# Moving the residual split for the MoE input from GpSimd to the Vector engine, in both layers

A Trainium2 kernel in raw Bass, reviewed for correctness before it was run.

## The reference

~~~python
import jax, jax.numpy as jnp
from jax import lax
import numpy as np
D_MODEL = 2048
BATCH = 1
SEQ = 256
DEPTH = 2
N_A_LAYERS = DEPTH // 2
N_B_LAYERS = DEPTH - N_A_LAYERS
POOL_WINDOWS = (2, 4, 8, 16)
N_POOL_GROUPS = len(POOL_WINDOWS)
POOL_GROUP_DIM = D_MODEL // N_POOL_GROUPS
HEAD_DIM = 128
N_HEADS = D_MODEL // HEAD_DIM
Q_BLOCK = 128
N_GROUPS = 4
EXPERTS_PER_GROUP = 4
N_EXPERTS = N_GROUPS * EXPERTS_PER_GROUP
TOP_K_IN_GROUP = 2
D_FF_EXPERT = D_MODEL // 4
EPS = 1e-6
kernel_name = "hybrid_pool_stickbreak_hmoe"
def rmsnorm(x, g):
    xf = x.astype(jnp.float32)
    y = xf * lax.rsqrt(jnp.mean(xf * xf, axis=-1, keepdims=True) + EPS)
    return (y * g.astype(jnp.float32)).astype(x.dtype)
def pool_mixer(x, pool_w, pool_scale):
    B, S, D = x.shape
    xf = x.reshape(B, S, N_POOL_GROUPS, POOL_GROUP_DIM).astype(jnp.float32)
    csum = jnp.cumsum(xf, axis=1)
    pos = jnp.arange(S)
    outs = []
    for gi, w in enumerate(POOL_WINDOWS):
        c = csum[:, :, gi]
        c_prev = jnp.pad(c, ((0, 0), (w, 0), (0, 0)))[:, :S]
        cnt = jnp.minimum(pos + 1, w).astype(jnp.float32)[None, :, None]
        outs.append((c - c_prev) / cnt - xf[:, :, gi])
    pooled = jnp.stack(outs, axis=2).astype(x.dtype)
    y = jnp.einsum("bsgc,gcd->bsgd", pooled, pool_w).reshape(B, S, D)
    return y * pool_scale
def head_rms(x, g):
    xf = x.astype(jnp.float32)
    y = xf * lax.rsqrt(jnp.mean(xf * xf, axis=-1, keepdims=True) + EPS)
    return (y * g.astype(jnp.float32)).astype(x.dtype)
def shared_kv(h, kv_norm, w_kv, k_norm):
    B, S, D = h.shape
    kv = rmsnorm(h, kv_norm) @ w_kv
    k, v = jnp.split(kv, 2, axis=-1)
    k = head_rms(k.reshape(B, S, N_HEADS, HEAD_DIM), k_norm)
    v = v.reshape(B, S, N_HEADS, HEAD_DIM)
    return k.transpose(0, 2, 1, 3), v.transpose(0, 2, 1, 3)
def stick_breaking(q, k, v):
    S = q.shape[2]
    scale = HEAD_DIM ** -0.5
    outs = []
    for b0 in range(0, S, Q_BLOCK):
        n_k = b0 + Q_BLOCK
        qb = q[:, :, b0:n_k]
        kb = k[:, :, :n_k]
        vb = v[:, :, :n_k]
        z = jnp.einsum("bhqd,bhkd->bhqk", qb, kb).astype(jnp.float32) * scale
        t_pos = b0 + jnp.arange(Q_BLOCK)
        s_pos = jnp.arange(n_k)
        causal = s_pos[None, :] < t_pos[:, None]
        log_keep = jnp.where(causal, jax.nn.log_sigmoid(-z), 0.0)
        after = lax.cumsum(log_keep, axis=3, reverse=True) - log_keep
        a = jnp.where(causal, jnp.exp(jax.nn.log_sigmoid(z) + after), 0.0)
        outs.append(jnp.einsum("bhqk,bhkd->bhqd", a.astype(vb.dtype), vb))
    return jnp.concatenate(outs, axis=2)
def stick_breaking_layer(x, k, v, w_q, q_norm, w_o):
    B, S, D = x.shape
    q = head_rms((x @ w_q).reshape(B, S, N_HEADS, HEAD_DIM), q_norm)
    o = stick_breaking(q.transpose(0, 2, 1, 3), k, v)
    return o.transpose(0, 2, 1, 3).reshape(B, S, D) @ w_o
def hier_moe(x, w_grp, b_grp, w_rt, b_rt, w_gate, w_up, w_down):
    B, S, D = x.shape
    T = B * S
    xt = x.reshape(T, D)
    grp_logits = (xt @ w_grp + b_grp).astype(jnp.float32)
    grp_prob = jax.nn.softmax(grp_logits, axis=-1)
    g_idx = jnp.argmax(grp_logits, axis=-1)
    g_w = jnp.take_along_axis(grp_prob, g_idx[:, None], axis=-1)
    exp_logits = (jnp.einsum("td,gde->tge", xt, w_rt) + b_rt).astype(jnp.float32)
    sel = jnp.take_along_axis(exp_logits, g_idx[:, None, None], axis=1)[:, 0]
    top_v, top_i = lax.top_k(sel, TOP_K_IN_GROUP)
    top_w = jax.nn.softmax(top_v, axis=-1) * g_w
    within = jnp.sum(jax.nn.one_hot(top_i, EXPERTS_PER_GROUP, dtype=jnp.float32)
                     * top_w[..., None], axis=1)
    gate = (jax.nn.one_hot(g_idx, N_GROUPS, dtype=jnp.float32)[:, :, None]
            * within[:, None, :]).reshape(T, N_EXPERTS).astype(x.dtype)
    h = jax.nn.silu(jnp.einsum("td,edf->tef", xt, w_gate)) * jnp.einsum("td,edf->tef", xt, w_up)
    y = jnp.einsum("tef,efd->td", h * gate[:, :, None], w_down)
    return y.reshape(B, S, D)
def setup_inputs(seed: int = 0) -> dict:
    key = jax.random.key(seed)
    ks = jax.random.split(key, 20)
    f32 = jnp.float32
    D, C, HD, F = D_MODEL, POOL_GROUP_DIM, HEAD_DIM, D_FF_EXPERT
    def nrm(k, shape, fan_in):
        return jax.random.normal(k, shape, f32) * fan_in ** -0.5
    def gain(k, shape):
        return 1.0 + 0.05 * jax.random.normal(k, shape, f32)
    return {
        "x": jax.random.normal(ks[0], (BATCH, SEQ, D), f32),
        "norm_mix": gain(ks[1], (DEPTH, D)),
        "norm_ffn": gain(ks[2], (DEPTH, D)),
        "pool_w": nrm(ks[3], (N_A_LAYERS, N_POOL_GROUPS, C, C), C),
        "pool_scale": gain(ks[4], (N_A_LAYERS, D)),
        "kv_norm": gain(ks[5], (D,)),
        "w_kv": nrm(ks[6], (D, 2 * D), D),
        "k_norm": gain(ks[7], (HD,)),
        "w_q": nrm(ks[8], (N_B_LAYERS, D, D), D),
        "q_norm": gain(ks[9], (N_B_LAYERS, HD)),
        "w_o": nrm(ks[10], (N_B_LAYERS, D, D), D),
        "moe_w_grp": nrm(ks[11], (DEPTH, D, N_GROUPS), D),
        "moe_b_grp": 0.01 * jax.random.normal(ks[12], (DEPTH, N_GROUPS), f32),
        "moe_w_rt": nrm(ks[13], (DEPTH, N_GROUPS, D, EXPERTS_PER_GROUP), D),
        "moe_b_rt": 0.01 * jax.random.normal(ks[14], (DEPTH, N_GROUPS, EXPERTS_PER_GROUP), f32),
        "moe_w_gate": nrm(ks[15], (DEPTH, N_EXPERTS, D, F), D),
        "moe_w_up": nrm(ks[16], (DEPTH, N_EXPERTS, D, F), D),
        "moe_w_down": nrm(ks[17], (DEPTH, N_EXPERTS, F, D), F),
    }
def reference(x, norm_mix, norm_ffn, pool_w, pool_scale, kv_norm, w_kv, k_norm,
              w_q, q_norm, w_o, moe_w_grp, moe_b_grp, moe_w_rt, moe_b_rt,
              moe_w_gate, moe_w_up, moe_w_down):
    h = x
    k = v = None
    for i in range(DEPTH):
        if i < N_A_LAYERS:
            h = h + pool_mixer(rmsnorm(h, norm_mix[i]), pool_w[i], pool_scale[i])
        else:
            j = i - N_A_LAYERS
            if j == 0:
                k, v = shared_kv(h, kv_norm, w_kv, k_norm)
            h = h + stick_breaking_layer(rmsnorm(h, norm_mix[i]), k, v,
                                         w_q[j], q_norm[j], w_o[j])
        h = h + hier_moe(rmsnorm(h, norm_ffn[i]), moe_w_grp[i], moe_b_grp[i],
                         moe_w_rt[i], moe_b_rt[i], moe_w_gate[i], moe_w_up[i],
                         moe_w_down[i])
    return h
_drawn_inputs = setup_inputs
def setup_inputs(seed=0):
    import zlib
    import numpy as np
    out = dict(_drawn_inputs(seed))
    spreads = {}
    factors = {'k_norm': 3.891, 'q_norm': 3.918, 'moe_b_grp': 5.177, 'moe_b_rt': 4.401}
    for name, (base, spread) in spreads.items():
        noise = np.random.default_rng([zlib.crc32(name.encode()), seed]).standard_normal(out[name].shape)
        drawn = base * np.exp(spread * noise) if base else spread * noise
        out[name] = __import__('jax').numpy.asarray(drawn.astype(out[name].dtype))
    for name, factor in factors.items():
        out[name] = (out[name] * factor).astype(out[name].dtype)
    return out
~~~

## The kernel before

This version passed the check below.

Parts that the change does not touch are left out, as marked.

~~~python
from contextlib import ExitStack
import numpy as np
import concourse.bass as bass
from concourse import mybir
F32 = mybir.dt.float32
BF16 = mybir.dt.bfloat16
I32 = mybir.dt.int32
ALU = mybir.AluOpType
ACT = mybir.ActivationFunctionType
AX_X = mybir.AxisListType.X
P = 128
SEQ = 256
D = 2048
NT = SEQ // P
KD = D // P
NG = 4
GD = D // NG
WINDOWS = (2, 4, 8, 16)
HD = 128
NH = D // HD
HG = NH // NG
EXP = 16
EPG = EXP // NG
FF = 512
KF = FF // P
CAP = 64
NPAIR = EXP // 2
NBLK = 4
BLK = D // NBLK
SLOTS = 12
PAIR_SLOTS = 2 * SLOTS
EXTRA = 5
MOE_SLOTS = NPAIR * PAIR_SLOTS - EXTRA
UNIT_BUFS = 3
EPS = 1e-6
BIG = 1e30
F32R = mybir.dt.float32r
ZC = SEQ + P
C_ID, C_TRI, C_ONE, C_NSUF, C_NONE, C_ADD = 0, 128, 256, 384, 512, 640
C_IOTA = C_ADD + ZC
C_RANK = C_IOTA + CAP
C_STACK = C_RANK + 4
C_END = C_STACK + 20
BANDS = NG * 3 * P
V_MIX, V_KV, V_Q, V_FFN, V_HEAD, V_END = 0, 16, 32, 48, 80, 82
# ... lines 46 to 66 left out
def build(nc, x, norm_mix, norm_ffn, pool_w, pool_scale, kv_norm, w_kv, k_norm, w_q, q_norm, w_o,
          w_grp, b_grp, w_rt, b_rt, w_gate, w_up, w_down, table, bands, out):
    with ExitStack() as ctx:
        def sb(name, shape, dt=F32):
            return ctx.enter_context(nc.sbuf_tensor(name, shape, dt))
        def sem(name):
            return ctx.enter_context(nc.semaphore(name))
# ... lines 74 to 93 left out
        KB = 1024
        ARENA = -(-nc.sbuf_base // 32) * 32
# ... lines 96 to 152 left out
        ps = ctx.enter_context(nc.psum_tensor("ps", [P, 8, 512], F32))
# ... lines 154 to 179 left out
        mix_done = sem("mix_done")
        resid_added = sem("resid_added")
        dve_step = sem("dve_step")
        hi_done = sem("hi_done")
        rest_done = [sem(f"rest_done{t}") for t in range(NT)]
        mid_done = [sem(f"mid_done{t}") for t in range(NT)]
        lo_done = [sem(f"lo_done{t}") for t in range(NT)]
        route_mm = sem("route_mm")
        route_act = sem("route_act")
# ... lines 189 to 223 left out
        START_MOE = [NG, NG + MOE_SLOTS + NG * SLOTS + NBLK * 4]
        START_ATT = START_MOE[0] + MOE_SLOTS
        START_O = START_ATT + NG * SLOTS
        UNIT_ATT = 2 * NG
        UNIT_O = UNIT_ATT + 2 * NG * SLOTS
        ADD_BASE = [8, 16 + 8 * NPAIR]
        ADD_O = 8 + 8 * NPAIR
        TURN_ROUTE = [8, 24]
        TURN_ATT = 16
        TILE0_ATT = NG
        TILE0_O = NG + 3 * NG
        SSQ = [2, 2 + 8, 2 + 8 + 2, 2 + 8 + 2 + 8]
        TABLES = 16 * 7
        SMALLS = 16 * 6
# ... lines 238 to 265 left out
        WARM_START, WARM_ROUTE, WARM_PICK = 56, 24, 10
        TURN_AT = 11
        WS_EXTRA = 3
        MIX_BANKS = (4, 2)
        X_BANKS = (0, 1, 2, 3, 6, 7, 0, 1)
        def in_tiles(s, t, c):
            return parts[:, s, t, c * BLK:(c + 1) * BLK].rearrange("q (j p) -> q j p", j=4)
        def rest_tiles(t):
            return rest[:, t].rearrange("q (j p) -> q j p", j=4)
        def resid_tiles(t, c):
            return resid[:, t, c * BLK:(c + 1) * BLK].rearrange("q (p j) -> q j p", j=4)
        def resid_top(t, c):
            return resid[:, t, c * BLK:(c + 1) * BLK].bitcast(BF16).rearrange("q (p j h) -> q j p h", j=4, h=2)[:, :, :, 1]
        def rest_top(t):
            return rest[:, t].bitcast(BF16).rearrange("q (j p h) -> q j p h", j=4, h=2)[:, :, :, 1]
        block = ctx.enter_context(nc.Block())
        @block.sync
        def _(sp):
# ... lines 284 to 337 left out
            sp.dma_start(vec_rows[V_HEAD:V_HEAD + 1, :], k_norm.rearrange("(a p) -> a p", a=1)).then_inc(table_loaded, 16)
            sp.dma_start(vec_rows[V_HEAD + 1:V_END, :], q_norm).then_inc(band_loaded, 16)
            sp.dma_start(const[:], table).then_inc(table_loaded, 16)
            load(0, pool_w_v[0])
            for g in range(2):
                sp.dma_start(scale_row[:, g, :], pool_scale[:, g * BLK:(g + 1) * BLK].to_broadcast([P, BLK])).then_inc(scale_loaded[g], 16)
            for l in range(2):
                sp.dma_start(route_rows[:, l, 0], w_grp[l].rearrange("(k p) g -> k (p g)", k=KD)).then_inc(route_loaded, 16)
                sp.dma_start(route_rows[:, l, 1:5], w_rt[l].rearrange("g (k p) e -> k g (p e)", k=KD)).then_inc(route_loaded, 16)
            for g in range(1, NG):
                load(g, pool_w_v[g])
            for l in range(2):
                sp.dma_start(ffn_gain[:, l, :].rearrange("p (q j) -> p q j", j=4),
                             norm_ffn[l].rearrange("(q p j) -> p q j", q=NBLK, j=4)).then_inc(smalls_loaded, 16)
                sp.dma_start(bias[:, l, 0:4], b_grp[l:l + 1, :].to_broadcast([P, 4])).then_inc(smalls_loaded, 16)
                sp.dma_start(bias[:, l, 4:20], b_rt[l:l + 1].rearrange("a g e -> a (g e)").to_broadcast([P, EXP])).then_inc(smalls_loaded, 16)
            moe(0)
            def group(g, n, i):
                for kind, src in enumerate((w_kv_v[g], w_q_v[g], w_kv_v[g + NG])):
                    for q in range(4):
                        load(n + 4 * kind + q, src[:, 4 * q:4 * q + 4, :], None, i, SLOTS)
            group(0, START_ATT, 0)
            with sp.Fori(1, NG) as g:
                group(g, START_ATT + SLOTS, g - 1)
            for b in range(NBLK):
                for q in range(4):
                    load(START_O + 4 * b + q, w_o_v[b, :, 4 * q:4 * q + 4, :])
            moe(1)
            for m in range(8):
                c, t = m // 2, m % 2
                sp.wait_ge(resid_added, ADD_BASE[1] + 8 * (NPAIR - 1) + m + 1)
                sp.dma_start(out[0, t * P:(t + 1) * P, c * BLK:(c + 1) * BLK],
                             resid[:, t, c * BLK:(c + 1) * BLK]).then_inc(stored, 16)
            sp.wait_ge(stored, 16 * 8)
        @block.gpsimd
        def _(pool):
            def inverse_rms(n):
                pool.wait_ge(ms_done, n + 1)
                nc.gpsimd.tensor_tensor(rs[:], ssq[:], half[:, 0:NT], ALU.pow).then_inc(rs_done, 1)
            def left(l, c):
                if l + c:
                    pool.wait_ge(lo_done[1], NBLK * l + c)
                    pool.wait_ge(mid_done[1], NBLK * l + c)
                pool.wait_ge(resid_added, (0, ADD_O)[l] + 2 * c + 2)
                nc.gpsimd.tensor_tensor(rest_tiles(1), resid_tiles(1, c), resid_top(1, c),
                                        ALU.subtract).then_inc(rest_done[1], 1)
            def third(l, c, t):
                pool.wait_ge(rest_done[t], NBLK * l + c + 1)
                nc.gpsimd.tensor_tensor(in_tiles(2, t, c), rest_tiles(t), rest_top(t),
                                        ALU.subtract).then_inc(lo_done[t], 1)
            def residual_parts(l):
                for c in range(NBLK - 1):
                    left(l, c)
                    third(l, c, 1)
                third(l, NBLK - 1, 0)
                inverse_rms(2 * l + 1)
                third(l, NBLK - 1, 1)
            nc.gpsimd.memset(half[:], -0.5).then_inc(pool_step, 1)
            pool.wait_ge(pool_step, 1)
            inverse_rms(0)
            for g in range(2, NG):
                pool.wait_ge(mixed_done, 2 * (g - 2) + 2)
                pool.dma_start(scale_row[:, g % 2, :], pool_scale[:, g * BLK:(g + 1) * BLK].to_broadcast([P, BLK])).then_inc(scale_loaded[g], 16)
            residual_parts(0)
            inverse_rms(2)
            hs = head_ssq[:, :, :].rearrange("p t h -> p (t h)")
            hr = head_rs[:, :, :].rearrange("p t h -> p (t h)")
            with pool.Fori(0, NG) as g:
                for kind in range(2):
                    pool.wait_ge(head_sums, 2 * g + kind + 1)
                    nc.gpsimd.tensor_tensor(hr, hs, half[:, :], ALU.pow).then_inc(head_rs_done, 1)
            residual_parts(1)
        @block.scalar
        def _(act):
            for t in range(NT):
                act.dma_start(resid[:, t, :], x[0, t * P:(t + 1) * P, :]).then_inc(x_loaded[t], 16)
            act.dma_start(band[:, :, :, :], bands.rearrange("p (g b q) -> p g b q", g=NG, b=3)).then_inc(band_loaded, 16)
            def unit(u, n, h, gain=None, used=True, i=0, per_u=0, per_n=0):
                if used:
                    act.wait_ge(unit_used, u - UNIT_BUFS + 1 + i * per_u)
                slot_in(act, n, i, per_n)
                dst = ws[:, u % UNIT_BUFS, 0]
                if gain is None:
                    nc.scalar.activation(dst, four(n)[:, 2 * h:2 * h + 2, :], ACT.Copy).then_inc(unit_hi, 1)
                else:
                    for k in range(2):
                        last = nc.scalar.activation(dst[:, k, :], four(n)[:, 2 * h + k, :], ACT.Copy,
                                                    scale=vecs[:, gain + k:gain + k + 1])
                    last.then_inc(unit_hi, 1)
            def squares_and_first(l, c):
                act.wait_ge(resid_added, (0, ADD_O)[l] + 2 * c + 2)
                for t in range(NT):
                    if c + t or l:
                        act.wait_ge(ssq_done, SSQ[2 * l] + 2 * c + t)
                    nc.scalar.activation(junk[:, :], resid[:, t, c * BLK:(c + 1) * BLK], ACT.Square,
                                         accum_out=ssq_part[:, t, c:c + 1]).then_inc(ssq_done, 1)
                for t in range(NT):
                    nc.scalar.activation(in_tiles(0, t, c), resid_top(t, c), ACT.Copy).then_inc(hi_done, 1)
            def second(l, c, t):
                act.wait_ge(rest_done[t], NBLK * l + c + 1)
                nc.scalar.activation(in_tiles(1, t, c), rest_top(t), ACT.Copy).then_inc(mid_done[t], 1)
            def moe(l):
                n0 = NPAIR * PAIR_SLOTS * l
                act.wait_ge(route_mm, 4 * l + 1)
                nc.scalar.activation(logitsT[:, :], ps[:, 6, 0:SEQ], ACT.Copy).then_inc(hidT_done, 1)
                second(l, NBLK - 1, 0)
                second(l, NBLK - 1, 1)
                act.wait_ge(route_dve, 3 * l + 1)
                nc.scalar.activation(route4[:, 0], route4[:, 0], ACT.Exp).then_inc(route_act, 1)
                act.wait_ge(route_dve, 3 * l + 2)
                nc.scalar.activation(route1[:, 3, :, 1:5], route1[:, 3, :, 1:5], ACT.Exp).then_inc(route_act, 1)
# ... lines 449 to 538 left out
            def group(g, i, first=False, last=False):
                G = g + i
# ... lines 541 to 574 left out
            def o_unit(j):
                unit(UNIT_O + j, START_O + j // 2, j % 2)
            act.wait_ge(resid_added, ADD_O)
            att_unit(0, 0)
            for b in range(8):
# ... lines 580 to 615 left out
                    o_unit(8 * c + 8)
                    o_unit(8 * c + 9)
                squares_and_first(1, c)
                if c + 1 < NBLK:
                    o_unit(8 * c + 10)
                    o_unit(8 * c + 11)
                    second(1, c, 0)
                    second(1, c, 1)
                    for j in range(8 * c + 12, 8 * c + 16):
                        o_unit(j)
            moe(1)
        @block.vector
        def _(dve):
            steps = [0]
            def step(ins):
                steps[0] += 1
                ins.then_inc(dve_step, 1)
                dve.wait_ge(dve_step, steps[0])
            def per_feature(gain, n, width):
                return gain.unsqueeze(2).to_broadcast([P, n, width])
            def unit(u, n, h, gain=None, i=0, per_u=0):
                dve.wait_ge(unit_hi, u + 1 + i * per_u)
                b = u % UNIT_BUFS
                src = four(n)[:, 2 * h:2 * h + 2, :]
                if gain is None:
                    nc.vector.tensor_tensor(ws[:, b, 1], src, ws[:, b, 0].bitcast(F32), ALU.subtract).then_inc(unit_lo, 1)
                else:
                    for k in range(2):
                        last = nc.vector.scalar_tensor_tensor(
                            out=ws[:, b, 1, k, :], in0=src[:, k, :], scalar=vecs[:, gain + k:gain + k + 1],
                            in1=ws[:, b, 0, k, :].bitcast(F32), op0=ALU.mult, op1=ALU.subtract)
                    last.then_inc(unit_lo, 1)
            def left(l, c, t):
                if l + c:
                    dve.wait_ge(lo_done[t], NBLK * l + c)
                    dve.wait_ge(mid_done[t], NBLK * l + c)
                dve.wait_ge(resid_added, (0, ADD_O)[l] + 2 * c + t + 1)
                nc.vector.tensor_tensor(rest_tiles(t), resid_tiles(t, c), resid_top(t, c),
                                        ALU.subtract).then_inc(rest_done[t], 1)
            def third(l, c):
                dve.wait_ge(rest_done[0], NBLK * l + c + 1)
                nc.vector.tensor_tensor(in_tiles(2, 0, c), rest_tiles(0), rest_top(0),
                                        ALU.subtract).then_inc(lo_done[0], 1)
            def router_rows(l, c):
                for j in range(2):
                    dve.wait_ge(turned, TURN_ROUTE[l] + 2 * c + j + 1)
                    k = 4 * c + 2 * j
                    nc.vector.tensor_tensor(xr[:, k:k + 2, :],
                                            ps[:, turn_bank(l, c) + j, :].rearrange("p (k t) -> p k t", k=2),
                                            per_feature(vecs[:, V_FFN + KD * l + k:V_FFN + KD * l + k + 2], 2, SEQ),
                                            ALU.mult).then_inc(turned_out, 1)
            def mean_square(n, whole):
                dve.wait_ge(ssq_done, SSQ[n])
                if not whole:
                    step(nc.vector.tensor_reduce(ssq[:, :], ssq_part[:, :, :], AX_X, ALU.add))
                nc.vector.tensor_scalar(ssq[:, :], ssq[:, :], 1.0 / D, EPS, ALU.mult, ALU.add).then_inc(ms_done, 1)
            def moe(l):
                n0 = NPAIR * PAIR_SLOTS * l
                add0 = ADD_BASE[l]
                left(l, NBLK - 1, 0)
                router_rows(l, NBLK - 1)
                mean_square(2 * l + 1, False)
                left(l, NBLK - 1, 1)
                dve.wait_ge(rs_done, 2 * l + 2)
                dve.wait_ge(route_mm, 4 * l + 2)
                for t in range(NT):
                    last = nc.vector.scalar_tensor_tensor(out=lg[:, t, :], in0=ps[:, 7, 32 * t:32 * t + 20],
                                                          scalar=rs[:, t:t + 1], in1=bias[:, l, :], op0=ALU.mult,
                                                          op1=ALU.add)
                step(last)
                LOGITS = lg[:, :, :].rearrange("p t (r e) -> p t r e", r=5)
                HOT1, HOT2, SEL2, SCORE = (route5[:, j] for j in range(4))
                TOP1, TOP2, BEST, DIFF, DENOM, W1, W2, SUM = (route1[:, j] for j in range(8))
                GROUP_EXP, WITHIN, WITHIN2 = (route4[:, j] for j in range(3))
                GROUP = HOT1[:, :, 0, :]
                def wide(a, n=5):
                    return a.unsqueeze(3).to_broadcast([P, NT, n, 4])
                def first_best(src, top, hot):
                    step(nc.vector.tensor_reduce(top, src, AX_X, ALU.max))
                    step(nc.vector.tensor_tensor(SCORE, src, wide(top), ALU.is_ge))
                    step(nc.vector.tensor_tensor(SCORE, SCORE, rank.unsqueeze(1).unsqueeze(1).to_broadcast([P, NT, 5, 4]),
                                                 ALU.mult))
                    step(nc.vector.tensor_reduce(BEST, SCORE, AX_X, ALU.max))
                    step(nc.vector.tensor_tensor(hot, SCORE, wide(BEST), ALU.is_equal))
                first_best(LOGITS, TOP1, HOT1)
                nc.vector.tensor_tensor(GROUP_EXP, LOGITS[:, :, 0, :], TOP1[:, :, 0:1].to_broadcast([P, NT, 4]),
                                        ALU.subtract).then_inc(route_dve, 1)
                step(nc.vector.scalar_tensor_tensor(out=SEL2, in0=HOT1, scalar=-BIG, in1=LOGITS,
                                                    op0=ALU.mult, op1=ALU.add))
                first_best(SEL2, TOP2, HOT2)
                step(nc.vector.tensor_tensor(SCORE, HOT1, HOT2, ALU.add))
                nc.vector.tensor_tensor(member[:, :, :].rearrange("p t (g e) -> p t g e", g=NG),
                                        wide(GROUP, NG), SCORE[:, :, 1:5, :], ALU.mult).then_inc(member_done, 1)
                nc.vector.tensor_tensor(DIFF, TOP2, TOP1, ALU.subtract).then_inc(route_dve, 1)
                step(nc.vector.tensor_copy(rs_parts[:, :, 0], rs[:, :]))
                step(nc.vector.tensor_tensor(rs_rest[:, :], rs[:, :], rs_parts[:, :, 0], ALU.subtract))
                step(nc.vector.tensor_copy(rs_parts[:, :, 1], rs_rest[:, :]))
                step(nc.vector.tensor_tensor(rs_parts[:, :, 2], rs_rest[:, :], rs_parts[:, :, 1], ALU.subtract))
                nc.vector.tensor_copy(side[:, :, 0, 0:3], rs_parts[:, :, :])
                nc.vector.tensor_copy(side[:, :, 1, 0:3], rs_parts[:, :, :])
                nc.vector.memset(slot_of[:, :, EXP:EXP + 2], 0.0)
                dve.wait_ge(route_mm, 4 * l + 3)
                dve.wait_ge(member_done, l + 1)
# ... lines 719 to 747 left out
                step(nc.vector.tensor_copy(gate_parts[:, :, 0:EXP, 0], gate_rs[:, :, :]))
                step(nc.vector.tensor_tensor(gate_rest[:, :, :], gate_rs[:, :, :], gate_parts[:, :, 0:EXP, 0], ALU.subtract))
                step(nc.vector.tensor_copy(gate_parts[:, :, 0:EXP, 1], gate_rest[:, :, :]))
                step(nc.vector.tensor_tensor(gate_parts[:, :, 0:EXP, 2], gate_rest[:, :, :], gate_parts[:, :, 0:EXP, 1],
                                             ALU.subtract))
                make_side(0)
                def tokens_out(n, b):
# ... lines 755 to 768 left out
                def add_rows(i):
                    for m in range(8):
                        c, t = m // 2, m % 2
                        dve.wait_ge(mix_done, 8 * NPAIR * l + 8 * i + m + 1)
                        rb = resid[:, t, c * BLK:(c + 1) * BLK]
                        nc.vector.tensor_tensor(rb, rb, ps[:, 4 + t, :], ALU.add).then_inc(resid_added, 1)
                def pair(i, before=None):
                    if before is not None:
                        add_rows(before)
                    for b in range(2):
# ... lines 779 to 787 left out
                        for c in range(NBLK):
                            h = c % 2
                            dve.wait_ge(y_hi_done, NBLK * (EXP * l + 2 * i + b) + c + 1)
                            nc.vector.tensor_tensor(y_lo[c][CAP * b:CAP * b + CAP, :], ps[CAP * h:CAP * h + CAP, 2 + c // 2, :],
                                                    y_hi[CAP * b:CAP * b + CAP, c, :].bitcast(F32),
                                                    ALU.subtract).then_inc(y_lo_done, 1)
                pair(0)
                with dve.Fori(1, NPAIR) as i:
                    pair(i, i - 1)
                add_rows(NPAIR - 1)
                with dve.If(most_count > CAP):
                    dve.wait_ge(resid_added, add0 + 8 * NPAIR)
                    for n in range(4 * NT):
                        t, k = n // 4, 4 * (n % 4)
# ... lines 802 to 827 left out
            nc.vector.tensor_copy(counters[:, 0, :], tri)
            nc.vector.tensor_copy(ident_b[:, :], ident).then_inc(vec_done, 1)
            dve.wait_ge(rs_done, 1)
            dve.wait_ge(band_loaded, 32)
            for t, (lo, hi) in enumerate(((0, 2), (2, 3))):
                nc.vector.tensor_scalar(band_s[:, :, lo:hi, :], band[:, :, lo:hi, :], rs[:, t:t + 1], None,
                                        ALU.mult).then_inc(band_done, 1)
            for u in range(UNIT_BUFS):
                unit(u, u // 2, u % 2)
            for b in range(8):
                dve.wait_ge(xs_hi, b + 1)
                for k in range(2):
                    last = nc.vector.scalar_tensor_tensor(
                        out=xs[:, 1, 2 * b + k, :], in0=ps[:, b, k * SEQ:(k + 1) * SEQ],
                        scalar=vecs[:, V_MIX + 2 * b + k:V_MIX + 2 * b + k + 1],
                        in1=xs[:, 0, 2 * b + k, :].bitcast(F32), op0=ALU.mult, op1=ALU.subtract)
                last.then_inc(xs_lo, 1)
            dve.wait_ge(vec_turned, 2)
            for l in range(2):
                nc.vector.tensor_copy(w_route[:, 320 * l:320 * l + 320].rearrange("p (k e) -> p k e", e=20),
                                      ps[:, l, 0:320].rearrange("p (e k) -> p k e", e=20)).then_inc(vec_done, 1)
            dve.wait_ge(smalls_loaded, SMALLS)
            for g in range(NG):
                for u in (2 * g + 3, 2 * g + 4):
                    if u < UNIT_ATT:
                        unit(u, u // 2, u % 2)
                for t in range(NT):
                    if t == 0:
                        dve.wait_ge(scale_loaded[g], 16)
                        dve.wait_ge(tile0_done, g + 1)
                    else:
                        dve.wait_ge(unit_used, 2 * g + 2)
                    mixed = ps[:, MIX_BANKS[g % 2] + t, :]
                    nc.vector.tensor_tensor(mixed, mixed, scale_row[:, g % 2, :], ALU.mult).then_inc(mixed_done, 1)
                    rb = resid[:, t, g * BLK:(g + 1) * BLK]
                    dve.wait_ge(mixed_done, 2 * g + t + 1)
                    nc.vector.tensor_tensor(rb, rb, mixed, ALU.add).then_inc(resid_added, 1)
                if g:
                    router_rows(0, g - 1)
                    left(0, g - 1, 0)
                    third(0, g - 1)
            moe(0)
            def att_unit(g, j, i=0):
                kind = j % 24 // 8
                unit(UNIT_ATT + 24 * g + j, START_ATT + SLOTS * g + j // 2, j % 2,
                     (V_KV, V_Q, V_KV)[kind] + 2 * (j % 8), i, 24)
            def head_squares(g, kind):
                for t in range(NT):
                    dve.wait_ge(proj_out, 6 * g + 2 * kind + t + 1)
                    dve.wait_ge(table_loaded, TABLES)
                    nc.vector.tensor_tensor(squares[:, :, :], raw[:, t], raw[:, t], ALU.mult).then_inc(sq_done, 1)
                    dve.wait_ge(sq_done, 8 * g + 4 * kind + 2 * t + 1)
                    nc.vector.tensor_reduce(head_ssq[:, t, :], squares[:, :, :], AX_X, ALU.add).then_inc(sq_done, 1)
                    dve.wait_ge(sq_done, 8 * g + 4 * kind + 2 * t + 2)
                nc.vector.tensor_scalar(head_ssq[:, :, :], head_ssq[:, :, :], 1.0 / HD, EPS,
                                        ALU.mult, ALU.add).then_inc(head_sums, 1)
            def head_scale(g, kind):
                dve.wait_ge(head_rs_done, 2 * g + kind + 1)
                nc.vector.tensor_tensor(raw[:, :, :, :], raw[:, :, :, :],
                                        head_rs[:, :, :].unsqueeze(3).to_broadcast([P, NT, HG, HD]),
                                        ALU.mult).then_inc(head_normed, 1)
            def softplus(g):
                dve.wait_ge(ln_done, g + 1)
                nc.vector.scalar_tensor_tensor(out=soft[:, :, :], in0=ps[:, 0:HG, 0:ZC], scalar=0.0, in1=lnk[:, :, :],
                                               op0=ALU.max, op1=ALU.add).then_inc(soft_done, 1)
            def masked(g):
                dve.wait_ge(soft_done, 2 * g + 1)
                nc.vector.scalar_tensor_tensor(out=soft[:, :, :],
                                               in0=const[:, C_ADD:C_ADD + ZC].unsqueeze(1).to_broadcast([P, HG, ZC]),
                                               scalar=0.0, in1=soft[:, :, :], op0=ALU.is_ge,
                                               op1=ALU.mult).then_inc(soft_done, 1)
            def shift(g):
                dve.wait_ge(cum_done, g + 1)
                nc.vector.tensor_tensor(lnk[:, :, :], ps[:, 0:HG, 0:ZC],
                                        const[:, C_ADD:C_ADD + ZC].unsqueeze(1).to_broadcast([P, HG, ZC]),
                                        ALU.add).then_inc(shift_done, 1)
            def outputs(g):
                for b in range(2):
                    dve.wait_ge(o_done, 2 * g + b + 1)
                    nc.vector.tensor_copy(oT[:, bass.ds(HG * g + 2 * b, 2), :],
                                          ps[:, 6 + b, :].rearrange("p (h q) -> p h q", h=2)).then_inc(o_out, 1)
            def group(g, i, first=False, last=False):
                G = g + i
# ... lines 911 to 943 left out
            for b in range(8):
                dve.wait_ge(xs_hi, 8 + b + 1)
                nc.vector.tensor_tensor(xs[:, 1, 2 * b:2 * b + 2, :],
                                        ps[:, X_BANKS[b], :].rearrange("p (k t) -> p k t", k=2),
                                        xs[:, 0, 2 * b:2 * b + 2, :].bitcast(F32), ALU.subtract).then_inc(xs_lo, 1)
                if b == 3:
                    att_unit(0, 1)
# ... lines 951 to 953 left out
            group(NG - 1, 0, last=True)
            def o_chunk(c):
                dve.wait_ge(xs_hi, 16 + c + 1)
                if c < 3:
                    nc.vector.tensor_tensor(xs[:, 1, 4 * c:4 * c + 4, :], oT[:, 4 * c:4 * c + 4, :],
                                            xs[:, 0, 4 * c:4 * c + 4, :].bitcast(F32), ALU.subtract).then_inc(xs_lo, 1)
                else:
                    nc.vector.tensor_tensor(xs[:, 1, 12:16, :].rearrange("p (b h) t -> p b (h t)", b=2), ps[:, 6:8, :],
                                            xs[:, 0, 12:16, :].rearrange("p (b h) t -> p b (h t)", b=2).bitcast(F32),
                                            ALU.subtract).then_inc(xs_lo, 1)
            o_chunk(0)
            o_chunk(1)
            o_unit(2)
            o_unit(3)
            softplus(NG - 1)
            masked(NG - 1)
            o_chunk(2)
            o_unit(4)
            shift(NG - 1)
            o_unit(5)
            o_unit(6)
            o_unit(7)
            o_chunk(3)
            for c in range(NBLK):
                if c + 1 < NBLK:
                    o_unit(8 * c + 8)
                    o_unit(8 * c + 9)
                for t in range(NT):
                    if t == 0:
                        dve.wait_ge(tile0_done, TILE0_O + c + 1)
                    else:
                        dve.wait_ge(unit_used, UNIT_O + 8 * c + 8)
                    rb = resid[:, t, c * BLK:(c + 1) * BLK]
                    nc.vector.tensor_tensor(rb, rb, ps[:, 4 + t, :], ALU.add).then_inc(resid_added, 1)
                if c + 1 < NBLK:
                    o_unit(8 * c + 10)
                    left(1, c, 0)
                    o_unit(8 * c + 11)
                    o_unit(8 * c + 12)
                    third(1, c)
                    o_unit(8 * c + 13)
                    router_rows(1, c)
                    o_unit(8 * c + 14)
                    o_unit(8 * c + 15)
            moe(1)
        @block.tensor
        def _(pe):
            mm = nc.tensor.matmul
            def unit(u, tiles, first, last_unit, free=None, i=0, per_u=0, bank=4):
                pe.wait_ge(unit_lo, u + 1 + i * per_u)
                b = u % UNIT_BUFS
                for t in range(NT):
                    if first and free is not None:
                        free(t)
                    for j, k in enumerate(tiles):
                        cols = slice(t * P, (t + 1) * P)
                        for n, (px, pw) in enumerate(((0, 0), (0, 1), (1, 0))):
                            last = mm(ps[:, bank + t, :], xs[:, px, k, cols], ws[:, b, pw, j, :],
                                      start=(first and j == 0 and n == 0), stop=(last_unit and j == 1 and n == 2))
                    if last_unit and t == 0:
                        last.then_inc(tile0_done, 1)
                last.then_inc(unit_used, 1)
            def turn_block(l, c):
                pe.wait_ge(resid_added, (0, ADD_O)[l] + 2 * c + 2)
                if l == 0:
                    if c == 0:
                        pe.wait_ge(vec_done, 3)
                    else:
                        pe.wait_ge(turned_out, 2 * (c - 1) + 2)
                elif c > 1:
                    pe.wait_ge(turned_out, 8 + 2 * (c - 2) + 2)
                for j in range(4):
                    k = 4 * c + j
                    for t in range(NT):
                        col = (j % 2) * SEQ + t * P
                        last = nc.tensor.transpose(ps[:, turn_bank(l, c) + j // 2, col:col + P],
                                                   resid[:, t, k * P:(k + 1) * P], ident)
                    if j % 2:
                        last.then_inc(turned, 1)
            def route_block(l, c):
                pe.wait_ge(turned_out, 8 * l + 2 * c + 2)
# ... lines 1035 to 1045 left out
            def moe(l):
# ... lines 1047 to 1078 left out
                PICKS = (NPAIR + 1) * l
                XG = (EXP + 1) * l
                pe.wait_ge(hi_done, 8 * (l + 1))
                for t in range(NT):
                    pe.wait_ge(mid_done[t], NBLK * (l + 1))
                    pe.wait_ge(lo_done[t], NBLK * (l + 1))
                pe.wait_ge(pick_done, PICKS + 1)
                gather(0, range(KD))
# ... lines 1087 to 1102 left out
                def put_rows(i, m):
                    c, t = m // 2, m % 2
                    if t == 0:
                        pe.wait_ge(y_lo_done, NBLK * (EXP * l + 2 * i + 1) + c + 1)
                    pe.wait_ge(resid_added, add0 + 8 * i + m - 1)
                    mm(ps[:, 4 + t, :], putT[:, t * P:(t + 1) * P], y_hi[:, c, :], start=True, stop=False)
                    mm(ps[:, 4 + t, :], putT[:, t * P:(t + 1) * P], y_lo[c], start=False, stop=True).then_inc(mix_done, 1)
# ... lines 1110 to 1161 left out
                with pe.If(count > CAP):
                    o = over[l]
                    pe.wait_ge(resid_added, add0 + 8 * NPAIR)
                    pe.wait_ge(xg_done, 2 * (EXP + 1) * (l + 1))
                    for t in range(NT):
# ... lines 1167 to 1221 left out
            for g in range(NG):
                def read(t, g=g):
                    if g > 1:
                        pe.wait_ge(resid_added, 2 * (g - 2) + t + 1)
                unit(2 * g, (4 * g, 4 * g + 1), True, False, read, bank=MIX_BANKS[g % 2])
                unit(2 * g + 1, (4 * g + 2, 4 * g + 3), False, True, bank=MIX_BANKS[g % 2])
# ... lines 1228 to 1233 left out
            for b in range(8):
                pe.wait_ge(resid_added, ADD_O - 8 + 2 * (b // 2) + 2)
                if b >= 6:
                    pe.wait_ge(xs_lo, 8 + b - 6 + 1)
# ... lines 1238 to 1281 left out
            def group(g, i, first):
                G = g + i
# ... lines 1284 to 1308 left out
            def o_unit(j):
                def free(t):
                    if j == 0:
                        pe.wait_ge(proj_out, 6 * NG - 1 + t)
                    else:
                        pe.wait_ge(resid_added, ADD_O + 2 * (j // 8 - 1) + t + 1)
                if j < 8 and j % 2 == 0:
                    pe.wait_ge(xs_lo, 16 + j // 2 + 1)
# ... lines 1317 to 1338 left out
_INS = ["x", "norm_mix", "norm_ffn", "pool_w", "pool_scale", "kv_norm", "w_kv", "k_norm", "w_q", "q_norm", "w_o",
        "moe_w_grp", "moe_b_grp", "moe_w_rt", "moe_b_rt", "moe_w_gate", "moe_w_up", "moe_w_down"]
def kernel(**inputs):
# ... lines 1342 to 1346 left out
    for name in [*_INS, *tables]:
        a = tables[name] if name in tables else np.ascontiguousarray(inputs[name])
        arrays[f"in_{name}"] = a
        args.append(nc.dram_tensor(f"in_{name}", a.shape, mybir.dt.from_np(a.dtype), kind="ExternalInput").ap())
    out = nc.dram_tensor("out_rows", (1, SEQ, D), F32, kind="ExternalOutput").ap()
# ... lines 1352 to 1355 left out
~~~

## The change

The residual rows are split into three bf16 parts for the MoE matmuls. GpSimd used to compute the remainder for token tile 1 in all chunks but the last and its third part in every chunk, plus the last third part of tile 0. This version gives all of that work to the Vector engine by adding a `t` argument to `third` and interleaving both tiles with the existing mixing and `o_unit` work. GpSimd keeps only the `pow` for the inverse RMS, the scale loads and the small memset, so the statistic no longer queues behind long elementwise subtractions.

~~~diff
--- before.py
+++ after.py
@@ -373,41 +373,23 @@
         def _(pool):
             def inverse_rms(n):
                 pool.wait_ge(ms_done, n + 1)
                 nc.gpsimd.tensor_tensor(rs[:], ssq[:], half[:, 0:NT], ALU.pow).then_inc(rs_done, 1)
-            def left(l, c):
-                if l + c:
-                    pool.wait_ge(lo_done[1], NBLK * l + c)
-                    pool.wait_ge(mid_done[1], NBLK * l + c)
-                pool.wait_ge(resid_added, (0, ADD_O)[l] + 2 * c + 2)
-                nc.gpsimd.tensor_tensor(rest_tiles(1), resid_tiles(1, c), resid_top(1, c),
-                                        ALU.subtract).then_inc(rest_done[1], 1)
-            def third(l, c, t):
-                pool.wait_ge(rest_done[t], NBLK * l + c + 1)
-                nc.gpsimd.tensor_tensor(in_tiles(2, t, c), rest_tiles(t), rest_top(t),
-                                        ALU.subtract).then_inc(lo_done[t], 1)
-            def residual_parts(l):
-                for c in range(NBLK - 1):
-                    left(l, c)
-                    third(l, c, 1)
-                third(l, NBLK - 1, 0)
-                inverse_rms(2 * l + 1)
-                third(l, NBLK - 1, 1)
             nc.gpsimd.memset(half[:], -0.5).then_inc(pool_step, 1)
             pool.wait_ge(pool_step, 1)
             inverse_rms(0)
             for g in range(2, NG):
                 pool.wait_ge(mixed_done, 2 * (g - 2) + 2)
                 pool.dma_start(scale_row[:, g % 2, :], pool_scale[:, g * BLK:(g + 1) * BLK].to_broadcast([P, BLK])).then_inc(scale_loaded[g], 16)
-            residual_parts(0)
+            inverse_rms(1)
             inverse_rms(2)
             hs = head_ssq[:, :, :].rearrange("p t h -> p (t h)")
             hr = head_rs[:, :, :].rearrange("p t h -> p (t h)")
             with pool.Fori(0, NG) as g:
                 for kind in range(2):
                     pool.wait_ge(head_sums, 2 * g + kind + 1)
                     nc.gpsimd.tensor_tensor(hr, hs, half[:, :], ALU.pow).then_inc(head_rs_done, 1)
-            residual_parts(1)
+            inverse_rms(3)
         @block.scalar
         def _(act):
             for t in range(NT):
                 act.dma_start(resid[:, t, :], x[0, t * P:(t + 1) * P, :]).then_inc(x_loaded[t], 16)
@@ -651,12 +633,12 @@
                     dve.wait_ge(mid_done[t], NBLK * l + c)
                 dve.wait_ge(resid_added, (0, ADD_O)[l] + 2 * c + t + 1)
                 nc.vector.tensor_tensor(rest_tiles(t), resid_tiles(t, c), resid_top(t, c),
                                         ALU.subtract).then_inc(rest_done[t], 1)
-            def third(l, c):
-                dve.wait_ge(rest_done[0], NBLK * l + c + 1)
-                nc.vector.tensor_tensor(in_tiles(2, 0, c), rest_tiles(0), rest_top(0),
-                                        ALU.subtract).then_inc(lo_done[0], 1)
+            def third(l, c, t):
+                dve.wait_ge(rest_done[t], NBLK * l + c + 1)
+                nc.vector.tensor_tensor(in_tiles(2, t, c), rest_tiles(t), rest_top(t),
+                                        ALU.subtract).then_inc(lo_done[t], 1)
             def router_rows(l, c):
                 for j in range(2):
                     dve.wait_ge(turned, TURN_ROUTE[l] + 2 * c + j + 1)
                     k = 4 * c + 2 * j
@@ -674,9 +656,11 @@
                 add0 = ADD_BASE[l]
                 left(l, NBLK - 1, 0)
                 router_rows(l, NBLK - 1)
                 mean_square(2 * l + 1, False)
+                third(l, NBLK - 1, 0)
                 left(l, NBLK - 1, 1)
+                third(l, NBLK - 1, 1)
                 dve.wait_ge(rs_done, 2 * l + 2)
                 dve.wait_ge(route_mm, 4 * l + 2)
                 for t in range(NT):
                     last = nc.vector.scalar_tensor_tensor(out=lg[:, t, :], in0=ps[:, 7, 32 * t:32 * t + 20],
@@ -863,10 +847,11 @@
                     dve.wait_ge(mixed_done, 2 * g + t + 1)
                     nc.vector.tensor_tensor(rb, rb, mixed, ALU.add).then_inc(resid_added, 1)
                 if g:
                     router_rows(0, g - 1)
-                    left(0, g - 1, 0)
-                    third(0, g - 1)
+                    for t in range(NT):
+                        left(0, g - 1, t)
+                        third(0, g - 1, t)
             moe(0)
             def att_unit(g, j, i=0):
                 kind = j % 24 // 8
                 unit(UNIT_ATT + 24 * g + j, START_ATT + SLOTS * g + j // 2, j % 2,
@@ -989,10 +974,12 @@
                     o_unit(8 * c + 10)
                     left(1, c, 0)
                     o_unit(8 * c + 11)
                     o_unit(8 * c + 12)
-                    third(1, c)
+                    third(1, c, 0)
                     o_unit(8 * c + 13)
+                    left(1, c, 1)
+                    third(1, c, 1)
                     router_rows(1, c)
                     o_unit(8 * c + 14)
                     o_unit(8 * c + 15)
             moe(1)
~~~

## The check

The check is the build for the chip, then a run in the instruction-level simulator with its race detector on. The run must end, and the outputs must be finite and agree with the reference within bounds. The ways it can end:

A. it passes
B. a data race: two accesses to the same memory (SBUF, PSUM or DRAM) that nothing orders, a PSUM bank conflict among them
C. a semaphore race: a wait that different increments can meet, or an increment or clear that is not ordered with a wait and can change what the wait sees
D. deadlock or hang: instructions wait on each other for ever, whether the build finds the cycle, the simulator stops, or the run times out
E. NaN or inf turns up in an output or on the way
F. wrong values: finite, but they differ from the reference by more than the check allows
G. a read of memory that was never written or still holds another tile's data, or an access out of bounds
H. the build refuses the kernel: no space, an operand or instruction that the hardware rules do not allow, or a check of the builder such as low-precision accumulation
I. the chip stops the program with an error

## The review, before the run

**Semaphore counts.** For each layer and tile, `left` and `third` still run once per c = 0..3. `rest_done[t]` and `lo_done[t]` therefore still gain 4 per layer, now all from the Vector engine. `mid_done[t]` still comes from ScalarE's `second`. `rs_done` still reaches 4 in the order `inverse_rms(0)`, (1), (2), (3). The counts agree.

**Races on `rest`.** `left(l, c, t)` waits on `lo_done[t]` and `mid_done[t]` at `NBLK * l + c`, so both readers of the previous chunk have finished. `third` waits on `rest_done[t]`. No access is left unordered by the move.

**`parts` in layer 1.** `in_tiles(2, t, c)` is overwritten behind the same `resid_added` chain as before. Shapes, views and dtypes are the same expressions on another engine, so no new uninitialised read appears.

**`rs` and `ssq`.** `inverse_rms(1)` and `inverse_rms(3)` now wait only on `ms_done`. The Vector engine increments it after its own earlier reads of `rs`. The consumer still waits for `rs_done >= 2 * l + 2`. This looks safe.

**Layer 0 order.** In trip g the Vector engine runs `left(0, g-1, 0)`, `third`, `left(0, g-1, 1)`, `third`, with no unit between them. The tile 1 steps add one outside need, `mid_done[1] >= g-1`, met by ScalarE's `second` of the previous chunk. ScalarE's layer 0 order is not shown, but tile 0 already had the matching need. In `moe(l)`, `router_rows(l, 3)` precedes the tile 1 work. PE can therefore raise `route_mm`, and ScalarE can pass its `logitsT` copy and reach both `second` calls.

**Layer 1 output projection: least trust.** After `squares_and_first(1, c)`, ScalarE issues in this order:

- `o_unit(8 * c + 10)` and `o_unit(8 * c + 11)`
- `second(1, c, 0)`
- `second(1, c, 1)`
- `for j in range(8 * c + 12, 8 * c + 16): o_unit(j)`

The changed Vector stream is:

- `o_unit(8 * c + 10)`, `left(1, c, 0)`
- `o_unit(8 * c + 11)`, `o_unit(8 * c + 12)`
- `third(1, c, 0)`, `o_unit(8 * c + 13)`
- `left(1, c, 1)`, `third(1, c, 1)`

Take c = 0, with `UNIT_O = 8 + 2 * 4 * 12 = 104`.

1. ScalarE finishes units 114 and 115, so `unit_hi` is 116. `second(1, 0, 0)` passes, because `left(1, 0, 0)` has raised `rest_done[0]` to 5.
2. `second(1, 0, 1)` then executes `act.wait_ge(rest_done[t], NBLK * l + c + 1)`, which is `rest_done[1] >= 5`. Layer 0 left it at 4. The only increment to 5 is now the Vector engine's `left(1, 0, 1)`.
3. The Vector engine reaches `o_unit(12)`, which is unit 116. It executes `dve.wait_ge(unit_hi, u + 1 + i * per_u)`, which is `unit_hi >= 117`. Only ScalarE's `o_unit(12)` supplies that, and it stands behind `second(1, 0, 1)`.

ScalarE waits for a Vector instruction two units further on, and the Vector engine waits for a ScalarE instruction behind that wait. The Trainium skill's PSUM page says ScalarE and VectorE queues are strict FIFO, so neither can reorder its way out.

PE then starves on `unit_lo` and GpSimd on `ms_done >= 4`. Nothing else increments either semaphore.

The old version escaped because GpSimd ran `left(1, c, 1)` as soon as `resid_added` allowed, independently of the Vector engine's unit order. Tile 0 is still correct, because `left(1, c, 0)` precedes `o_unit(8 * c + 12)`. Tile 1's `left` needed a place before that unit too.

**Numerics.** The same fp32 subtractions run on another engine, and results would be expected to agree if the program got through.

Chances: A 3%, B 1%, C 1%, D 93%, E 0.5%, F 0.5%, G 0.5%, H 0.5%, I 0%.

Forecast: D

## The result

The version deadlocked.

~~~text
DeadlockException: Deadlock detected!
simulate(): machine quiescent with 45 timeline(s) still parked — deadlock:
  core 0 I-1660: parked on SemWait { wait: SyncWait { sync_type: semaphore, id: 150, ant_name: Some("rest_done1"), wait_mode: sem_ge_imm, wait_value: Some(5), wait_reg: None }, receive_overhead_ns: 8 }
  core 0 I-1662: parked on DeviceAcquire { device: Engine { engine: Activation, component: WAIT_STAGE }, role: OTHER, parts: DeviceParts { mask: 65535, mode: 0 } }
  core 0 I-2862: parked on SemWait { wait: SyncWait { sync_type: semaphore, id: 136, ant_name: Some("unit_hi"), wait_mode: sem_ge_imm, wait_value: Some(117), wait_reg: None }, receive_overhead_ns: 7 }
  core 0 I-2864: parked on DeviceAcquire { device: Engine { engine: DVE, component: WAIT_STAGE }, role: OTHER, parts: DeviceParts { mask: 65535, mode: 0 } }
  core 0 I-2866: parked on DeviceAcquire { device: Engine { engine: DVE, component: WAIT_STAGE }, role: OTHER, parts: DeviceParts { mask: 65535, mode: 0 } }
  core 0 I-2869: parked on DeviceAcquire { device: Engine { engine: DVE, component: WAIT_STAGE }, role: OTHER, parts: DeviceParts { mask: 65535, mode: 0 } }
  core 0 I-579: parked on SemWait { wait: SyncWait { sync_type: semaphore, id: 137, ant_name: Some("unit_lo"), wait_mode: sem_ge_imm, wait_value: Some(118), wait_reg: None }, receive_overhead_ns: 0 }
  core 0 I-6346: parked on DeviceAcquire { device: Engine { engine: PE, component: WAIT_STAGE }, role: OTHER, parts: DeviceParts { mask: 65535, mode: 0 } }
  core 0 I-6346: parked on SemWait { wait: SyncWait { sync_type: semaphore, id: 137, ant_name: Some("unit_lo"), wait_mode: sem_ge_imm, wait_value: Some(117), wait_reg: None }, receive_overhead_ns: 29 }
  core 0 I-6347: parked on DeviceAcquire { device: Engine { engine: PE, component: WAIT_STAGE }, role: OTHER, parts: DeviceParts { mask: 65535, mode: 0 } }
  core 0 I-6348: parked on DeviceAcquire { device: Engine { engine: PE, component: WAIT_STAGE }, role: OTHER, parts: DeviceParts { mask: 65535, mode: 0 } }
  core 0 I-6349: parked on DeviceAcquire { device: Engine { engine: PE, component: WAIT_STAGE }, role: OTHER, parts: DeviceParts { mask: 65535, mode: 0 } }
  core 0 I-6350: parked on DeviceAcquire { device: Engine { engine: PE, component: WAIT_STAGE }, role: OTHER, parts: DeviceParts { mask: 65535, mode: 0 } }
  core 0 I-6351: parked on DeviceAcquire { device: Engine { engine: PE, component: WAIT_STAGE }, role: OTHER, parts: DeviceParts { mask: 65535, mode: 0 } }
[cut]
~~~

## The repair

A later version passed the same check. Against the failing version:

~~~diff
--- before.py
+++ after.py
@@ -967,24 +967,24 @@
                     if t == 0:
                         dve.wait_ge(tile0_done, TILE0_O + c + 1)
                     else:
                         dve.wait_ge(unit_used, UNIT_O + 8 * c + 8)
                     rb = resid[:, t, c * BLK:(c + 1) * BLK]
                     nc.vector.tensor_tensor(rb, rb, ps[:, 4 + t, :], ALU.add).then_inc(resid_added, 1)
                 if c + 1 < NBLK:
                     o_unit(8 * c + 10)
                     left(1, c, 0)
+                    left(1, c, 1)
                     o_unit(8 * c + 11)
                     o_unit(8 * c + 12)
                     third(1, c, 0)
+                    third(1, c, 1)
                     o_unit(8 * c + 13)
-                    left(1, c, 1)
-                    third(1, c, 1)
                     router_rows(1, c)
                     o_unit(8 * c + 14)
                     o_unit(8 * c + 15)
             moe(1)
         @block.tensor
         def _(pe):
             mm = nc.tensor.matmul
             def unit(u, tiles, first, last_unit, free=None, i=0, per_u=0, bank=4):
                 pe.wait_ge(unit_lo, u + 1 + i * per_u)
~~~

## Which parts matter

Each of these was run through the same check:

- only the part of the repair at lines 976 to 976 (from `o_unit(8 * c + 11)`) of the failing version: failed with a data race ("RaceCondition: Single-core race (core 0) / READ(rest_59) without proper synchronization with prior op WRITE(rest_59) which is DVE instruction #624, but this READ is only synchronized with DVE instructions through #619. / Prior Instruction I-2874 : DVE TensorTensor wait:S[resid_added]>=74 out=[dt.float32@rest_59_set+512:[[1024, 128], [1, 512]]] in=[dt.float32@resid_set+2048:[[4096, 128], [1, 4], [4, 128]], dt.bfloat16@resid_set+4097:[[8192, 128], [2, 4], [8, 128]]] op=AluOpType.subtract  update:S[rest_done1]++1")
- only the part of the repair at lines 979 to 981 (from `o_unit(8 * c + 13)`) of the failing version: deadlocked, as before

## Why

The fault is the place of `left(1, c, 1)` in the Vector engine's output-projection loop. ScalarE waits for that call before it makes the units that the Vector engine consumes ahead of it.

**Code order on ScalarE, c = 0.** After `squares_and_first(1, c)` come `o_unit(8 * c + 10)`, `o_unit(8 * c + 11)`, `second(1, c, 0)`, `second(1, c, 1)`, and only then `for j in range(8 * c + 12, 8 * c + 16): o_unit(j)`.

**Code order on the Vector engine in the failing version, c = 0.** It runs `o_unit(8 * c + 10)`, `left(1, c, 0)`, `o_unit(8 * c + 11)`, `o_unit(8 * c + 12)`, `third(1, c, 0)`, `o_unit(8 * c + 13)`, then `left(1, c, 1)`.

**The two waits.**

- `second(1, 0, 1)` executes `act.wait_ge(rest_done[t], NBLK * l + c + 1)`, that is `rest_done[1]` at 5. Layer 0 raised it four times: c = 0..2 in the mixing loop and c = 3 in `moe(0)`. The fifth increment comes only from `left(1, 0, 1)`, which now lies behind `o_unit(12)` on the Vector engine.
- `UNIT_O` is 8 + 2 * 4 * 12 = 104, so `o_unit(12)` is unit 116. The Vector engine's `unit` waits for `unit_hi` at 117. That increment comes only from ScalarE's `o_unit(12)`, which lies behind `second(1, 0, 1)`.

Each engine therefore holds, behind its own wait, the increment that the other needs. The tool prints this pair: `rest_done1` with wait value 5 and `unit_hi` with wait value 117. Later instructions are parked at the `WAIT_STAGE` of `Activation` and `DVE`. I-6346 waits for `unit_lo` at 117, which is the Vector engine's output for unit 116; PE is a consequence and not a member of the cycle. The engine of I-579 is not printed.

Before the change, GpSimd ran this `left`, in a queue with no units in it, so the cycle did not exist.

**The repair.** Adding `left(1, c, 1)` before `o_unit(8 * c + 11)` lets `rest_done[1]` reach 5 before the Vector engine waits for unit 116. This cures the cycle: it moves the producer ahead of the blocking wait and relaxes no wait.

The run with that line alone did not report the deadlock. It failed with a race on `rest`, because the old call stayed and `left(1, c, 1)` ran twice. The printed write waits for `resid_added` at 74 = `ADD_O` (72) + 0 + 1 + 1, so it is a `left(1, 0, 1)`. The second call is the fifth Vector operation after the first, since the three units in between, `third(1, c, 0)` and the second `left` are one `tensor_tensor` each. That fits #619 and #624. The readers' wait at 5 is met by the first call, so it does not order them after the second write. The message does not say which reader it was.

The deletion of the late `left(1, c, 1)` is therefore also needed.

The run with only lines 979 to 981 deadlocked. That part deletes the late `left` and adds no other, so `rest_done[1]` still cannot reach 5 there. It says nothing on its own about where `third` belongs.

**What is not needed.** By the code, moving `third(1, c, 1)` plays no part in the cycle: it raises `lo_done[1]`, and neither of the two blocked waits reads that. A smaller repair would move only `left(1, c, 1)` ahead of `o_unit(8 * c + 12)` (not run). The layer 0 loop, the `moe` edits and the shortened GpSimd stream are unchanged in the version that passed.

## On a chip

It would hang on a chip as well. The Trainium skill's PSUM page says the ScalarE and VectorE queues are strict FIFO, so neither engine can run the later instruction that would release the other, and its page on debugging hangs names unsatisfiable semaphore waits as a cause of hangs. No run on a chip is shown.

## The review in hindsight

The review was right on the letter and on the cause. The deciding step was to lay ScalarE's order beside the Vector engine's for c = 0 and put numbers on both waits: `rest_done[1] >= 5` and `unit_hi >= 117`. The tool printed exactly these two values.

It also asked who supplies each increment and where that supplier stands in its own queue. That explains why tile 0 is safe and tile 1 is not, and its remark that "Tile 1's `left` needed a place before that unit too" is where the repair put the call.

The prediction that PE starves on `unit_lo` is confirmed at 117. The prediction that GpSimd waits on `ms_done >= 4` cannot be confirmed, since the tool's list is cut.

## What to carry to other kernels

When work moves from an engine of its own into another engine's in-order stream, correct totals of increments and waits are not enough. For each moved increment, list the engines that wait for it and what those engines signal later, and place the moved call before the first wait on any of those later signals, where its own waits can still be met. Look also for cycles that pass through a third engine. When moving a producer, delete the old call in the same edit: readers released by the first increment can race with the second write, and its extra increment can meet a later wait too early.
